# A change to a kernel

A Trainium2 kernel in raw Bass. Each change is traced through the code before it is run; then its result is given, and at the end why.

## The inputs

From the reference program:

~~~python
D_MODEL = 2048
BATCH = 1
SEQ = 256
DEPTH = 4
GRID_W = 64
CTX_LEN = 256
N_MIXERS = 3
EPS = 1e-6
F_GROUPS = 4
M_HEADS = 8
M_DQK = D_MODEL // (2 * M_HEADS)
M_DV = D_MODEL // M_HEADS
M_QK = M_HEADS * M_DQK
M_V = M_HEADS * M_DV
M_CHUNK = 64
M_IN = 2 * M_QK + 3 * M_V + 4 * M_HEADS
A_HEADS = 16
A_KV = 4
A_HD = 128
A_GROUP = A_HEADS // A_KV
A_Q = A_HEADS * A_HD
A_KVW = A_KV * A_HD
A_IN = 2 * A_Q + 2 * A_KVW
A_BLOCK = 128
A_ROT_AXIS = A_HD // 2
ROPE_THETA = 10000.0
N_FNET = (DEPTH + 2) // 3
N_MLSTM = (DEPTH + 1) // 3
N_ATTN = DEPTH // 3
DEPTH_2 = 1
N_HEADS = 16
HEAD_DIM = 64
N_KV = 4
HEADS_PER_KV = N_HEADS // N_KV
ATTN_WIDTH = N_HEADS * HEAD_DIM
KV_WIDTH = N_KV * HEAD_DIM
N_NSA_BRANCHES = 3
CMP_BLOCK = 32
CMP_STRIDE = 16
CMP_HIDDEN = 4 * HEAD_DIM
SEL_BLOCK = 64
N_SEL = 16
N_FORCED_LOCAL = 2
WINDOW = 512
Q_CHUNK = 32
FORCE_BONUS = 1e4
NEG_INF = -1e30
ROPE_THETA_2 = 500000.0
ROPE_DIM = HEAD_DIM // 4
HEAD_OUT_WIDTH = D_MODEL // N_HEADS
def setup_inputs(seed=0):
    out = dict(first_inputs(seed))
    for name, value in second_inputs(seed + 1).items():
        if name != "x":
            out[name + "_2"] = value
    return out
def setup_inputs(seed=0):
    import zlib
    import numpy as np
    out = dict(_drawn_inputs(seed))
    spreads = {}
    factors = {'norm_g': 3.314,
     'mlstm_hn': 8.0,
     'attn_qn': 8.0,
     'attn_kn': 8.0,
     'q_norm_g_2': 8.0,
     'k_norm_cmp_g_2': 8.0,
     'k_norm_slc_g_2': 8.0,
     'k_norm_swa_g_2': 8.0,
     'cmp_pos_emb_k_2': 8.0,
     'cmp_pos_emb_v_2': 6.128,
     'b_router_group_2': 8.0,
     'b_router_expert_2': 5.835}
    for name, (base, spread) in spreads.items():
        noise = np.random.default_rng([zlib.crc32(name.encode()), seed]).standard_normal(out[name].shape)
        drawn = base * np.exp(spread * noise) if base else spread * noise
        out[name] = __import__('jax').numpy.asarray(drawn.astype(out[name].dtype))
    for name, factor in factors.items():
        out[name] = (out[name] * factor).astype(out[name].dtype)
    return out
~~~

## The kernel

This version passes the check below. Parts that the changes do not touch are left out, as marked.

~~~python
import itertools
import numpy as np
import concourse.bass as bass
from concourse import mybir
from contextlib import ExitStack
F32 = mybir.dt.float32
I32 = mybir.dt.int32
F32R = mybir.dt.float32r
BF16 = mybir.dt.bfloat16
ALU = mybir.AluOpType
ACT = mybir.ActivationFunctionType
AX = mybir.AxisListType.X
# ... lines 13 to 25 left out
GC = GP // 4
# ... lines 27 to 32 left out
    def up(self, sig, *names):
        sig.n += sig.step
        for name in names:
            self.now.setdefault(name, []).append((sig.sem, sig.n))
        return sig.sem, sig.step
    def at(self, *names):
        return [t for name in names for t in self.known[name]] if self.known else []
# ... lines 40 to 47 left out
    def wait_ge(self, *tokens):
        for group in tokens:
            for sem, value in group:
                if value > self.seen.get(id(sem), 0):
                    self.seen[id(sem)] = value
                    self.engine.wait_ge(sem, value)
# ... lines 54 to 61 left out
def _program(nc, I, out, stack):
# ... lines 63 to 81 left out
    ARR = sb("ARR", [128, NAR], F32R)
    MOD = sb("MOD", [128, 4, 48, 2])
    ADAB = sb("ADAB", [128, 4, 48])
# ... lines 85 to 88 left out
    SML = sb("SML", [128, 640])
# ... lines 90 to 96 left out
    mm_done, hi_done, act_done = sig("mm_done"), sig("hi_done"), sig("act_done")
# ... lines 98 to 112 left out
    L = Ledger()
    place = {}
# ... lines 115 to 125 left out
        at = [0]
# ... lines 127 to 144 left out
    M_P = [cv(1536) for _ in range(2)]
    M_E2 = cv(512)
    M_VH, M_VL = (ARR[:, at:at + 1032].rearrange("p (t n) -> p t n", t=4) for at in (2048, 11784))
    M_PH = [ARR[:, 8712 + 1536 * d:10248 + 1536 * d] for d in range(2)]
    M_PL = [ARR[:, 5128 + 1536 * d:6664 + 1536 * d] for d in range(2)]
    M_IG, M_LF = M_P[0][:, 0:512], M_P[0][:, 512:1024]
    M_C, M_ONE = M_CS[0:104, 0:512], M_CS[0:104, 512:552]
    M_CU, M_MX, M_E1 = M_P[0][:, 1024:1536], M_P[1][:, 0:512], M_P[1][:, 512:1024]
    M_ACOL = SML[:, 0:160].rearrange("p (t r) -> p t r", t=4)
    M_ECOL = SML[:, 160:320].rearrange("p (t r) -> p t r", t=4)
    M_GB, M_HN = SML[:, 320:321], SML[:, 321:337]
    M_ST = [SML[:, 340 + 16 * i:356 + 16 * i] for i in range(4)]
    M_PC = [0, 512, 1024, 1280]
    M_USED = {(0, 0): (0, 512), (0, 1): (0, 512), (1, 0): (128, 512), (1, 1): (0, 512),
              (2, 0): (0, 256), (2, 1): (0, 128), (3, 0): (128, 256), (3, 1): (0, 256)}
    def m_span(k, d):
        a, b = M_USED[k, d]
        return slice(M_PC[k] + a, M_PC[k] + b), slice(a, b)
    M_KEYS = {0: ([0], [0, 1]), 1: ([0, 1], [1]), 2: ([0, 1, 2], [0, 1, 2, 3]), 3: ([0, 1, 2, 3], [0, 1, 3])}
    cv = carver()
    A_VT = cv(2048, "p (t n) -> p t n", t=4)
    cv(2048)
    A_KH, A_KL = (ARR[:, at:at + 2048].rearrange("p (g n) -> p g n", g=4) for at in (2048, 8192))
    A_QH, A_QL = (ARR[:, at:at + 512].rearrange("p (h n) -> p h n", h=2) for at in (10240, 10752))
    A_PM = [cv(1024, "p (t n) -> p t n", t=2) for _ in range(2)]
    A_PT = [cv(1024, "p (s n) -> p s n", s=4) for _ in range(2)]
    A_RAW = A_PM[1].rearrange("p t n -> p (t n)")
    A_TAB = A_PM[0].rearrange("p t n -> p (t n)")
    A_COS, A_SIN = (A_RAW[:, 256 * i:256 * i + 256].rearrange("p (t n) -> p t n", t=2) for i in range(2))
    A_GAIN = [A_RAW[:, 512 + 128 * i:640 + 128 * i].rearrange("p (t n) -> p t n", t=1) for i in range(4)]
    A_CQ, A_SQ = (SML[:, 256 * i:256 * i + 256].rearrange("p (t n) -> p t n", t=2) for i in range(2))
# ... lines 176 to 182 left out
    A_QS = [SML[:, 512 + 4 * i:516 + 4 * i] for i in range(2)]
    A_ST = [[SML[:, 520 + 8 * i + 4 * tb:524 + 8 * i + 4 * tb] for tb in range(2)] for i in range(2)]
    A_KS = SML[:, 536:552]
# ... lines 186 to 202 left out
    N_PS = [[N_PM[:, 0:256].rearrange("p (r n) -> p r n", r=2), N_PM[:, 512:1024].rearrange("p (r n) -> p r n", r=2)],
# ... lines 204 to 208 left out
    N_KC, N_VC = SML[:, 0:60], SML[:, 60:316].rearrange("p (g d) -> p g d", g=4)
    N_KN, N_PSC = SML[:, 316:320], SML[:, 320:336]
    N_GT = SML[:, 336:432].rearrange("p (t n) -> p t n", t=2)
    N_ST = [SML[:, 432 + 16 * i:448 + 16 * i] for i in range(8)]
# ... lines 213 to 221 left out
    N_SS = [SML[:, 496 + 16 * u:512 + 16 * u] for u in range(3)]
    N_GR = SML[:, 60:252]
# ... lines 224 to 233 left out
    GN = SML[:, 592:640]
    GE, GG = SML[:, 560:576], SML[:, 576:592]
# ... lines 236 to 240 left out
    E_RT, E_R, E_R2 = SML[:, 8:10], SML[:, 10:12], SML[:, 12:14]
    E_LA, E_LB = (M_CS[:, a:a + 12].rearrange("p (t n k) -> p t n k", t=2, n=3) for a in (288, 300))
    E_ORD = SML[:, 96:112].bitcast(I32)
    E_LT = SML[:, 128:168].rearrange("p (t n) -> p t n", t=2)
    E_C = SML[:, 168:521]
    E_RB, E_IDX4, E_IDX16, E_J, E_E32 = E_C[:, 0:20], E_C[:, 20:24], E_C[:, 24:40], E_C[:, 40:56], E_C[:, 56:72]
    E_D480, E_T32, E_BEFORE, E_TOK = E_C[:, 72:88], E_C[:, 88:95], E_C[:, 95:351], E_C[:, 351:353]
    E_SL = SML[:, 521:545].rearrange("p (b n) -> p b n", b=8)
# ... lines 249 to 272 left out
    def tile_of(u, j):
        return landing(u, slice(j, j + 1)).rearrange("p j a n -> p (j a) n" if u == 2 else "p j n -> p (j n)")
# ... lines 275 to 286 left out
        at = 256 * (1 - half) + 32 * (j % 8)
# ... lines 288 to 328 left out
    c2 = SML[:, 0:32]
    S2Q = AR[:, 8204:8718]
    S2 = S2Q[:, 2:514].rearrange("p (k n) -> p k n", n=32)[:, :, 0:2]
    SEL = SML[:, 64:68]
# ... lines 333 to 338 left out
        at = sum(map(len, LATER.values()))
# ... lines 340 to 372 left out
    def tensor_program(e):
# ... lines 374 to 405 left out
        def three(ps, job, wh, wl, c, cols, last=15):
# ... lines 407 to 448 left out
        def first_piece(tag, c0, banks, weight, block, ready, last):
            for c in (c0, c0 + 1):
                for m, ps in enumerate(banks):
                    w.wait_ge(L.at(*ready(c, m)))
                    for part in (0, 1):
                        e.matmul(ps, *weight(part, c - c0, m, block(HH_, c, m)), start=c == 0 and part == 0, stop=False)
            for c in (c0, c0 + 1):
                w.wait_ge(L.at(("h", tag, c)))
                for m, ps in enumerate(banks):
                    i = e.matmul(ps, *weight(0, c - c0, m, block(HL_, c, m)), start=False, stop=c == last)
            return i
        def kproject(tag, jobs, sources, cols, ready="h", between=()):
# ... lines 461 to 463 left out
            def columns(q, s, ms):
# ... lines 465 to 853 left out
        def mlstm():
# ... lines 855 to 871 left out
            i.then_inc(*L.up(mm_done, ("full", ("gt",))))
            for h in range(8):
# ... lines 874 to 876 left out
                for d in range(2):
# ... lines 878 to 880 left out
                    e.matmul(ps[:], M_ONE[:, row:row + 1].to_broadcast([104, 128]), M_C, start=True,
                             stop=True).then_inc(*L.up(mm_done, ("full", ("cb", h, d))))
                for k in range(4):
                    c0 = 0 if k < 2 else 256
# ... lines 885 to 889 left out
                    e.matmul(o, M_QL[:, 1, t], M_QH[:, 0, c0:512], start=False, stop=True).then_inc(
# ... lines 891 to 899 left out
                for tb in range(4):
                    for d in range(2):
                        ps = bank(4 + (2 * tb + d) % 4, ("pv", h, tb, d))
                        ks = M_KEYS[tb][d]
                        for m, k in enumerate(ks):
                            c = M_PC[k] + 128 * tb - (0 if k < 2 else 256)
                            ph, pl = M_PH[d][:, c:c + 128], M_PL[d][:, c:c + 128]
# ... lines 907 to 910 left out
                        i.then_inc(*L.up(mm_done, ("full", ("pv", h, tb, d)), ("p_used", h), ("v_used", h)))
# ... lines 912 to 922 left out
        def attn():
# ... lines 924 to 956 left out
            def values(h):
                g = slice(128 * (h // 4), 128 * (h // 4) + 128)
                ps = wrk(("ao", h))
                w.wait_ge(L.at(("pt", h), ("av", "e")))
# ... lines 961 to 996 left out
                def at():
                    turn_keys(g)
                    turn_keys(g + 1)
# ... lines 1000 to 1006 left out
        def nsa():
# ... lines 1008 to 1093 left out
            fill = N_FILL()
# ... lines 1095 to 1342 left out
    def scalar_program(e):
# ... lines 1344 to 1356 left out
        def cut_to(n):
            while cut[0] < min(n, len(plan["split"])):
# ... lines 1359 to 1363 left out
                e.activation(part_of(WH, s), place_of(plan["slot"][p])[:, 0:width(s)], ACT.Copy, scale=1.0).then_inc(
# ... lines 1365 to 1372 left out
        def root(tag, n):
# ... lines 1374 to 1377 left out
            e.activation(RT[:, 0:n // 128], ps[:, 0:n // 128], ACT.Sqrt, bias=EPSC[:], scale=1.0 / 2048).then_inc(
                *L.up(act_done, ("root", tag), *([] if tag == 3 else [("free", ("stat", tag))])))
            if tag == 3:
                e.activation(RT[:, 2:4], ps[:, 2:4], ACT.Sqrt, bias=EPSS[:], scale=1.0 / 2048).then_inc(
                    *L.up(act_done, ("root", tag), ("free", ("stat", tag))))
        def half_root(tag, part):
            w.wait_ge(L.at(("full", ("stat", tag, part)), ("table", tag)))
            e.activation(RT[:, 2 * part:2 * part + 2], place[("stat", tag, part)][:, 0:2], ACT.Sqrt, bias=EPSC[:],
# ... lines 1386 to 1394 left out
        def shifted(tag, j, i, cols, free):
# ... lines 1396 to 1400 left out
            e.activation(HH_[:, j, a:b], mo, ACT.Identity, bias=sh, scale=1.0).then_inc(
                *L.up(act_done, ("hh", tag, m)))
            if on_pool(cols, j, v):
                w.wait_ge(L.last(act_done))
                e.activation(mo, mo, ACT.Identity, bias=sh, scale=1.0).then_inc(*L.up(act_done, ("mo2", tag, m)))
        def split_norm(tag, before):
            def high(j, part):
                shifted(tag, j, part, ALL, [("full", ("out", before, 15, part))])
            def last_square(part, ready):
                w.wait_ge(L.at(("sum", before, 13), ready))
                t = slice(256 * part, 256 * part + 256)
# ... lines 1412 to 1433 left out
        def first_norm():
# ... lines 1435 to 1440 left out
            for u in range(8):
# ... lines 1442 to 1447 left out
                for j in (2 * u, 2 * u + 1):
                    if j == 1:
                        w.wait_ge(L.at(("full", ("rs", "x0")), ("mo", 0, 1)))
                        e.activation(RS, place[("rs", "x0")][:], ACT.Copy, scale=1.0).then_inc(
# ... lines 1452 to 1454 left out
                    for i, ((a, b), v) in enumerate(segments(ALL)):
                        w.wait_ge(L.at(("mo", 0, 2 * j + i), mod(0, 0, j)))
                        e.activation(HH_[:, j, a:b], MOR[(2 * j + i) % 4], ACT.Identity, bias=MOD[:, 0, j, v:v + 1],
# ... lines 1458 to 1481 left out
        def split_y(tag, n, cols, free):
            a, b = cols
            w.wait_ge(L.at(("y", tag, n)), L.at(*free))
            e.activation(HH_[:, n, a:b], YT[:, n, a:b], ACT.Copy, scale=1.0).then_inc(
                *L.up(act_done, ("yh", tag, n)))
        def outproject(tag, sq, free):
            w.wait_ge(L.at(*free))
            lag = 1
            for n in range(NB + lag):
# ... lines 1491 to 1504 left out
                if tag == "nsa" and n == NB:
                    w.wait_ge(L.at(("full", ("stat", "nsa"))), L.last(act_done))
                    e.activation(E_RT, place[("stat", "nsa")][:, 0:2], ACT.Sqrt, bias=EPSC[:], scale=1.0 / 2048).then_inc(
# ... lines 1508 to 1510 left out
        def rows_out(j):
            w.wait_ge(L.at(("full", ("tx", j)), ("full", ("po", 15))))
            e.activation(TX[:, :, 128 * j:128 * j + 128], place[("tx", j)][:, 0:256].rearrange("p (t n) -> p t n", t=2),
                         ACT.Copy, scale=1.0).then_inc(*L.up(act_done, ("rowx", j), ("free", ("tx", j))))
            e.activation(HH_[:, j, 0:256], place[("tx", j)][:, 0:256], ACT.Copy, scale=1.0).then_inc(
# ... lines 1516 to 1520 left out
        def adap_row(c):
# ... lines 1522 to 1525 left out
            e.activation(rows_of(c), place[("adr", c)][:, 0:32 * GP], ACT.Copy, scale=1.0).then_inc(
                *L.up(act_done, ("adrow", c), ("free", ("adr", c))))
        def first_row(b):
            w.wait_ge(L.at(("full", ("adr", 0, b))))
            e.activation(rows_of(0)[:, 128 * b:128 * b + 128], place[("adr", 0, b)][:, 0:128], ACT.Copy, scale=1.0).then_inc(
                *L.up(act_done, ("adrow", 0, b), ("free", ("adr", 0, b))))
        def odds(tag, g, tb):
# ... lines 1533 to 1535 left out
            e.activation(s[:, 0:1], ps[:, 0:1], ACT.Copy, scale=1.0).then_inc(*L.up(act_done, ("ab", tag, g)))
            e.activation(d, ps[:, 256:512], ACT.Copy, scale=1.0).then_inc(
                *L.up(act_done, ("ab", tag, g), ("odds", tag, g, tb)))
        w.wait_ge(L.at("c2"))
        e.activation(SML[:, 32:64], c2, ACT.Tanh, scale=0.5).then_inc(*L.up(act_done, "tc2"))
        w.wait_ge(L.at("const"))
        e.activation(SML[:, 68:69], EPSC[:], ACT.Sqrt, scale=1.0).then_inc(*L.up(act_done))
        def spread_in(v, q):
            w.wait_ge(L.at(("full", ("sc", v, q))))
            e.activation(SCB[:, v, 512 * q:512 * q + 512], place[("sc", v, q)][:], ACT.Copy, scale=1.0).then_inc(
# ... lines 1546 to 1551 left out
        def fnet(tag, before, jj, cols, free):
# ... lines 1553 to 1565 left out
            for kind, n in F_ORDER(tag):
# ... lines 1567 to 1571 left out
                elif kind == "mix":
                    for i in range(2):
# ... lines 1574 to 1578 left out
                        e.activation(F_Q[i][:, 0:ns, 1:128], ps[:, 0:256 * ns].rearrange("p (s t) -> p s t", s=ns)[:, :, 129:256],
                                     ACT.Copy, scale=MSK[:] if i == 0 else 1.0).then_inc(
                            *L.up(act_done, ("odd", tag, n, i)))
                elif kind == "gate":
# ... lines 1583 to 1588 left out
                    if in_halves(job):
                        w.wait_ge(L.at(("full", job)), L.at(*free))
                        e.activation(F_TMP[n % 2][:, 256:512], place[job][:, 256:512], ACT.Copy, scale=1.0).then_inc(
# ... lines 1592 to 1601 left out
            if tag == 3:
                w.wait_ge(L.at("ge2"))
                e.activation(GE, GE, ACT.Sqrt, bias=EPSC[:], scale=1.0).then_inc(*L.up(act_done, "ge"))
# ... lines 1605 to 1608 left out
        def mlstm():
            split_norm(1, 0)
            along(("first", 1))
            r = slice(0, 40)
            ps = place[("m_g",)]
            w.wait_ge(L.at(("full", ("m_g",)), "mlstm"))
            e.activation(M_IG[r], ps[0:40, :], ACT.Identity, bias=M_GB[0:40], scale=1.0).then_inc(
                *L.up(act_done, "m_ig"))
            e.activation(M_LF[r], ps[64:104, :], ACT.Identity, bias=M_GB[64:104], scale=1.0).then_inc(
# ... lines 1618 to 1621 left out
            e.activation(M_E1[r], M_E1[r], ACT.Exp, scale=-1.0).then_inc(*L.up(act_done))
            w.wait_ge(L.last(act_done))
            e.activation(M_E1[r], M_E1[r], ACT.Ln, bias=ONE[r, 0:1], scale=1.0).then_inc(*L.up(act_done, "m_ln"))
            def q_(h):
# ... lines 1626 to 1630 left out
                e.activation(M_QH[:, 0, :], place[("q", h)][:], ACT.Copy, scale=ASC).then_inc(*L.up(act_done, ("qe", h)))
            def k_(h):
# ... lines 1633 to 1637 left out
                e.activation(M_QH[:, 1, :], place[("k", h)][:], ACT.Copy, scale=1.0).then_inc(*L.up(act_done, ("ke", h)))
            def vo(h):
# ... lines 1640 to 1644 left out
                for tb in range(4):
                    e.activation(M_VH[:, tb, 0:256], place[("vo", h, tb)][:, 0:256], ACT.Copy, scale=1.0).then_inc(
# ... lines 1647 to 1652 left out
                if n == 15:
                    for m in range(4):
                        split_y(1, m, ALL, [("full", ("z", 15))])
                gate(("z", n), 512, M_E2, [("ysq", 7)] if n == 15 else [("gated", 1, n - 1)] if n % 2 else
                     [("ysq", n // 2 - 1)] if n else [])
            q_(0)
            k_(0)
            z_(0)
            cut_to(plan[("vo", 0)][0] + 6)
# ... lines 1662 to 1673 stand in the diff
                        w.wait_ge(L.at(("pp", h, k, d)))
                        e.activation(M_PH[d][:, at], M_P[d][:, at], ACT.Copy, scale=1.0).then_inc(
                            *L.up(act_done, ("ph", h, k, d)))
                    if k == 0 and h:
                        z_(2 * h)
                    elif k == 1 and h < 7:
                        z_(2 * h + 1)
                    elif k == 2 and h < 7:
                        q_(h + 1)
                    elif k == 3 and h < 7:
                        k_(h + 1)
                if h:
                    w.wait_ge(L.at(("hh_used", h - 1)))
                for tb in range(4):
                    w.wait_ge(L.at(("pvs", h, tb, 0)))
                    e.activation(M_HH[:, tb, :], place[("pv", h, tb, 0)][:, 0:256], ACT.Copy,
# ... lines 1690 to 1699 left out
                e.activation(s[:, 8:12], s[:, 4:8], ACT.Sqrt, bias=EPSC[:], scale=1.0 / 256).then_inc(
                    *L.up(act_done, ("yr", h)))
                w.wait_ge(L.at(("yi", h)))
                for tb in range(4):
                    e.activation(M_HH[:, tb, :], M_HH[:, tb, :], ACT.Copy, scale=s[:, 8 + tb:9 + tb]).then_inc(
# ... lines 1705 to 1712 left out
        def attn():
# ... lines 1714 to 1729 left out
            e.activation(A_KS, A_KS, ACT.Sqrt, bias=EPSC[:], scale=1.0 / 128).then_inc(*L.up(act_done, "ks"))
            def scaled_keys(tbs):
                w.wait_ge(L.at("kscale"))
                for tb in tbs:
                    w.wait_ge(L.at(("kroped", tb)))
                    for g in range(4):
                        k = A_KN[tb][:, 128 * g:128 * g + 128]
                        e.activation(k, k, ACT.Copy, scale=A_KS[:, 4 * tb + g:4 * tb + g + 1]).then_inc(
                            *L.up(act_done, ("kn", tb)))
            def turned_keys(g):
                w.wait_ge(L.at(("full", ("kt", g))))
                e.activation(A_KH[:, g, :], place[("kt", g)][:], ACT.Copy, scale=1.0).then_inc(*L.up(act_done, ("akh", g)))
# ... lines 1742 to 1755 left out
            def root_of(j):
                w.wait_ge(L.at(("qsum", j)))
                e.activation(A_QS[j % 2], A_QS[j % 2], ACT.Sqrt, bias=EPSQ[:], scale=1.0).then_inc(
                    *L.up(act_done, ("qroot", j)))
            def turned_queries(j):
# ... lines 1761 to 1763 left out
                e.activation(A_QH, place[("qt", j)].rearrange("p (h n) -> p h n", h=2), ACT.Copy, scale=1.0).then_inc(
                    *L.up(act_done, ("aqh", j)))
            def exponentials(h):
                if h >= 2:
                    w.wait_ge(L.at(("pm_used", h - 2)))
                for tb in range(2):
# ... lines 1770 to 1772 left out
                    e.activation(A_PM[h % 2][:, tb, :], place[("as", h, tb)][:], ACT.Exp, bias=s[:, 1:2],
                                 scale=A_QS[h // 2 % 2][:, n:n + 1], accum_out=s[:, 2:3]).then_inc(
                        *L.up(act_done, ("ax", h, tb), ("free", ("as", h, tb))))
            def turned(h):
# ... lines 1777 to 1779 left out
                e.activation(A_PT[h % 2][:, 2:4, :], place[("at", h, 1)].rearrange("p (s n) -> p s n", s=2), ACT.Copy,
                             scale=1.0).then_inc(*L.up(act_done, ("pt", h), ("free", ("at", h, 1))))
            def head(h):
                w.wait_ge(L.at(("full", ("yt", h))))
                e.activation(HH_[:, h, 0:256], place[("yt", h)][:, 0:256], ACT.Copy, scale=0.5).then_inc(
# ... lines 1785 to 1836 left out
        def gainnorm(tag, before, dst, free):
            root(before, 256)
            cut_to(plan["first"][tag] + NP - 1)
            for j in range(NB):
# ... lines 1841 to 1844 left out
                e.activation(dst(j), MOR[j % 4][:, 0:256], ACT.Copy, scale=1.0).then_inc(
                    *L.up(act_done, ("hh", tag, j)))
        def nsa():
            gainnorm("nsa", 3, lambda j: HH_[:, j, 256:512], [("full", ("out", 3, 15))])
            def rope_in(job, src, gain, free, n=256, ends=()):
                w.wait_ge(L.at("nsa_c"), L.at(*free))
                e.activation(N_SQ[:, 0:n], src, ACT.Square, scale=1.0).then_inc(*L.up(act_done, ("sq", *job)))
                e.activation(N_QG[:, 0:n], src, ACT.Copy, scale=gain).then_inc(
                    *L.up(act_done, ("qg", *job), *ends))
            def rope_root(job, n=256):
                w.wait_ge(L.at(("full", ("r1", *job))))
                e.activation(N_RQ[:, 0:n], place[("r1", *job)][:, 0:n], ACT.Sqrt, bias=EPSC[:],
# ... lines 1857 to 1863 left out
            def roots(u):
                w.wait_ge(L.at(("ss", u, 0), ("ss", u, 1)))
                e.activation(N_SS[u], N_SS[u], ACT.Sqrt, bias=EPSC[:], scale=1.0 / 64).then_inc(
                    *L.up(act_done, ("nr", u)))
            def turned_heads(u):
                w.wait_ge(L.at(("full", ("nq", u, 0))))
                e.activation(N_QB[:, 4 * u:4 * u + 2, :], place[("nq", u, 0)].rearrange("p (n t) -> p n t", n=2), ACT.Copy,
# ... lines 1871 to 1883 left out
            def hidden_in(i, hb):
                w.wait_ge(L.at(("full", ("hid", i, hb))))
                e.activation(N_ST[2 * i + hb][:, 0:1], place[("hid", i, hb)][:, 60:61], ACT.Copy, scale=1.0).then_inc(
# ... lines 1887 to 1891 left out
            for u, job in ((0, ("n_q", 1)), (1, ("n_k",)), (2, ("n_v",))):
                s0 = plan[job][0]
                for q in range(7):
# ... lines 1895 to 1899 left out
                    if q == 6:
                        if u < 2:
                            turned_heads(u)
                        else:
                            w.wait_ge(L.at(("full", ("nk", 0)), ("t2", 0)))
                            e.activation(N_KR[0], place[("nk", 0)].rearrange("p (g t) -> p g t", g=2), ACT.Copy,
# ... lines 1906 to 1910 left out
            e.activation(N_PW[0][:, 0:60], place[("kc2",)][:, 0:60], ACT.Copy, scale=0.5).then_inc(
# ... lines 1912 to 1926 left out
            def merge(n, way):
# ... lines 1928 to 1931 left out
                if in_halves(job):
                    e.activation(o, place[job][:, 256:512], ACT.Copy, scale=1.0).then_inc(*L.up(act_done, ("half", job)))
# ... lines 1934 to 1939 left out
            def pool_out(n):
# ... lines 1941 to 1943 left out
                e.activation(N_QG, place[("po", n)][:, 0:256], ACT.Copy, scale=N_PSC[:, n:n + 1]).then_inc(
                    *L.up(act_done, ("pox", n), ("free", ("po", n))))
            fill = N_FILL()
            def go(n):
                for _ in range(n):
                    if fill:
                        kind, *x = fill.pop(0)
# ... lines 1951 to 1958 left out
            e.activation(SML[0:15, 60:316], place[("vc2",)][0:15, 0:256], ACT.Copy, scale=0.5).then_inc(
                *L.up(act_done, "n_vc", ("free", ("vc2",))))
            for tb in range(2):
                go(2)
                w.wait_ge(L.at(("cmx", tb)))
                e.activation(N_CMP[:, tb, :], N_CMP[:, tb, :], ACT.Exp, scale=ISC).then_inc(
                    *L.up(act_done, ("cme", tb)))
            def exponentials(p):
                for i in range(2):
                    h = 2 * p + i
                    for tb in range(2):
# ... lines 1970 to 1973 left out
                        for br in range(2):
                            e.activation(P[:, br, :], P[:, br, :], ACT.Exp, bias=s[:, 2 + br:3 + br], scale=ISC,
# ... lines 1976 to 2001 left out
        def moe():
# ... lines 2003 to 2009 left out
            def first_exp():
# ... lines 2011 to 2014 left out
                e.activation(E_S[:, 92:94], E_S[:, 94:96], ACT.Exp, scale=1.0).then_inc(*L.up(act_done, "e_exp"))
# ... lines 2016 to 2019 left out
            def copies(u, which):
                for j in which:
# ... lines 2022 to 2028 left out
                    e.activation(out, source, ACT.Copy, scale=1.0).then_inc(
# ... lines 2030 to 2038 left out
            def high_out(q, b):
# ... lines 2040 to 2043 left out
                e.activation(out_at(q, b)[0], place[("slots_out", q, b)][:, 0:256], ACT.Copy, scale=1.0).then_inc(
# ... lines 2045 to 2079 left out
    def vector_program(e):
# ... lines 2081 to 2086 left out
        def tt(o, a, b, op, *names):
            e.tensor_tensor(o, a, b, op).then_inc(*done(*names))
        def ts(o, a, s1, s2, op0, op1, *names):
            e.tensor_scalar(o, a, s1, s2, op0, op1).then_inc(*done(*names))
# ... lines 2091 to 2094 left out
        def copy(o, a, *names):
            e.tensor_copy(o, a).then_inc(*done(*names))
# ... lines 2097 to 2101 left out
        def cut_to(n):
            while cut[0] < min(n, len(plan["split"])):
# ... lines 2104 to 2107 left out
                e.tensor_tensor(part_of(WL, s), place_of(plan["slot"][plan["split"][s]])[:, 0:width(s)],
                                part_of(WH, s).bitcast(F32), ALU.subtract).then_inc(
# ... lines 2110 to 2167 left out
        def mod_of(c):
            l, g = divmod(c, N1)
            turned = place[("adt", c)][:, 0:GP].rearrange("p (b j) -> p b j", j=4)
            bias = lambda b: ADAB[:, l, b].rearrange("p (b a) -> p b a", a=1).to_broadcast([128, GC, 2])
# ... lines 2172 to 2283 left out
        def split_norm(tag, before):
# ... lines 2285 to 2295 left out
            def low():
                j, part = late.pop(0)
                m, t = 2 * j + part, slice(256 * part, 256 * part + 256)
                w.wait_ge(L.at(("hh", tag, m)))
                stt(HL_[:, j, t], MOR[m % 4], MOD[:, tag, j, 1 - part:2 - part], HHF[:, j, t], ALU.add, ALU.subtract,
# ... lines 2301 to 2329 left out
        def split_y(tag, n, cols):
            a, b = cols
            w.wait_ge(L.at(("yh", tag, n)))
            tt(HL_[:, n, a:b], YT[:, n, a:b], HHF[:, n, a:b], ALU.subtract, ("ys", tag, n))
        def square_sum(tag, n):
            w.wait_ge(L.at(("sq", tag, n)), L.last(dve_done))
            r, x = (RS, SQR[n % 2]) if tag in ("x0", 0, 1, 3) else (RA, SQR[n % 2][:, 0:256])
            if n == 0:
                copy(r, x, ("sum", tag, n))
            else:
                tt(r, r, x, ALU.add, ("sum", tag, n))
        def low_rows(j):
            w.wait_ge(L.at(("rhi", j)))
            tt(HL_[:, j, 0:256], place[("tx", j)][:, 0:256], HHF[:, j, 0:256], ALU.subtract, ("rowl", j), ("free", ("tx", j)))
        def outproject(tag, cols):
# ... lines 2345 to 2347 left out
            for n in range(NB):
# ... lines 2349 to 2390 left out
                if tag == "nsa" and n == 12:
                    w.wait_ge(L.at("moe"))
                    copy(E_ONE, ONE[:])
                    copy(E_UPP, JUNK[:, 640:768], "moe_r")
# ... lines 2395 to 2412 left out
        stt(SML[:, 32:64], SML[:, 32:64], 1.0, c2, ALU.add, ALU.mult)
        w.wait_ge(L.last(dve_done), L.at("const"))
        scaled(S2, SML[:, 32:64].rearrange("p (k v) -> p k v", v=2), 0.5, ALU.mult, "s2")
        for n in range(NB - 1):
            square_sum("x0", n)
        for v, q in ((0, 0), (0, 2), (1, 0)):
            w.wait_ge(L.at(("full", ("sc", v, q))))
            copy(SCB[:, v, 512 * q:512 * q + 512], place[("sc", v, q)][:], ("scb", v, q), ("free", ("sc", v, q)))
        w.wait_ge(L.last(dve_done), L.at("const", "first"))
        def fnet(tag, before, jj, cols):
# ... lines 2423 to 2438 left out
            def apart(g):
                for i in range(2):
# ... lines 2441 to 2444 left out
                    if i == 0:
                        tt(F_SD[i][:, 0, 0:ns, :], even, q, ALU.add)
                        tt(F_SD[i][:, 1, 0:ns, :], even, q, ALU.subtract, *names)
# ... lines 2448 to 2451 left out
            def mul(n):
# ... lines 2453 to 2458 left out
                if b >= 2:
                    q = F_Q[1][0:1, 0:ns, :]
                    names = [("sp", tag, g), ("free", ("mid", tag, g))] if b == 3 else []
                    tt(near[0:1], mid, q, ALU.subtract if b == 2 else ALU.add)
                    tt(far[0:1], mid, q, ALU.add if b == 2 else ALU.subtract, *names)
# ... lines 2464 to 2509 left out
        def mlstm():
# ... lines 2511 to 2514 left out
            r = slice(0, 40)
            for at in range(0, 552, 128):
                n = min(128, 552 - at)
                tt(M_CS[:, at:at + n], ONE[:, 0:n], ONE[:, 0:n], ALU.subtract)
            w.wait_ge(L.last(dve_done))
            copy(M_ONE[r], IDN[r, 0:40])
            copy(M_ONE[64:104], IDN[r, 0:40])
# ... lines 2522 to 2526 left out
            tt(M_LF[r], M_LF[r], M_E1[r], ALU.subtract)
# ... lines 2528 to 2541 left out
            tt(M_E1[r], M_CU[r], M_MX[r], ALU.subtract)
            tt(M_IG[r], M_IG[r], M_CU[r], ALU.subtract, "m_a")
            w.wait_ge(L.last(dve_done))
            copy(M_C[r], M_E1[r])
            w.wait_ge(L.last(dve_done))
            tt(M_C[64:104], M_E1[r], M_C[r].bitcast(F32), ALU.subtract, "m_c")
# ... lines 2548 to 2560 left out
            def vo(h):
# ... lines 2562 to 2565 left out
                else:
                    one = ONE[:, 0:8].rearrange("p (t n) -> p t n", t=4)
                    copy(M_VH[:, :, 256:258], one)
                    tt(M_VL[:, :, 256:258], one, one, ALU.subtract)
                for tb in range(4):
                    w.wait_ge(L.at(("vh", h, tb), ("oe", h, tb)))
                    tt(M_VL[:, tb, 0:256], place[("vo", h, tb)][:, 0:256], M_VH[:, tb, 0:256].bitcast(F32), ALU.subtract,
# ... lines 2573 to 2577 left out
            def q_low(h):
                w.wait_ge(L.at(("qe", h)))
                stt(M_QL[:, 0, :], place[("q", h)][:], ASC, M_QH[:, 0, :].bitcast(F32), ALU.mult, ALU.subtract, ("ql", h),
                    ("free", ("q", h)))
            def k_low(h):
                w.wait_ge(L.at(("ke", h)))
                tt(M_QL[:, 1, :], place[("k", h)][:], M_QH[:, 1, :].bitcast(F32), ALU.subtract, ("kl", h),
                   ("free", ("k", h)))
            q_low(0)
            k_low(0)
            z_(0)
# ... lines 2589 to 2607 stand in the diff
                        w.wait_ge(L.at(("ph", h, k, d)))
                        tt(M_PL[d][:, at], M_P[d][:, at], M_PH[d][:, at].bitcast(F32), ALU.subtract, ("p", h, k, d))
                for k in range(4):
                    if k:
                        lows(k - 1)
                    for d in range(2):
                        at, s = m_span(k, d)
                        p = M_P[d][:, at]
                        w.wait_ge(L.at(("pa", h, k, d), ("full", ("S", h, k))))
                        tt(p, p, place[("S", h, k)][:, s], ALU.mult, ("pp", h, k, d), ("free", ("S", h, k)))
                    if k == 0 and h:
                        z_(2 * h)
                    elif k == 1 and h < 7:
                        z_(2 * h + 1)
                    elif k == 2 and h < 7:
                        along(("q", h + 1))
                        bg(2)
                    elif k == 3 and h < 7:
                        along(("k", h + 1))
                        q_low(h + 1)
                lows(3)
                if h < 7:
# ... lines 2630 to 2665 left out
        def attn():
# ... lines 2667 to 2683 left out
            for q in range(8):
                cut_to(s0 + q + NP)
                if q == 0:
                    for tb in range(4):
                        copy(A_VT[:, tb, :], place[("av", tb)][:], ("av", "e"), ("free", ("av", tb)))
# ... lines 2689 to 2715 left out
            def low_keys(g):
                w.wait_ge(L.at(("akh", g)))
                tt(A_KL[:, g, :], place[("kt", g)][:], A_KH[:, g, :].bitcast(F32), ALU.subtract, ("akl", g),
                   ("free", ("kt", g)))
            def low_queries(j):
                w.wait_ge(L.at(("aqh", j)))
                tt(A_QL, place[("qt", j)].rearrange("p (h n) -> p h n", h=2), A_QH.bitcast(F32), ALU.subtract, ("aql", j),
# ... lines 2723 to 2743 left out
            def turned(h):
# ... lines 2745 to 2751 left out
                copy(A_PT[h % 2][:, 0:2, :], place[("at", h, 0)].rearrange("p (s n) -> p s n", s=2), ("pt", h),
                     ("free", ("at", h, 0)))
            def values(h):
# ... lines 2755 to 2757 left out
                for tb in range(2):
                    t = slice(128 * tb, 128 * tb + 128)
# ... lines 2760 to 2762 left out
            def head(h):
                w.wait_ge(L.at(("yh", 2, h)))
                stt(HL_[:, h, 0:256], place[("yt", h)][:, 0:256], 0.5, HHF[:, h, 0:256], ALU.mult, ALU.subtract,
# ... lines 2766 to 2825 left out
        def gainnorm(tag, before, gain, dst):
# ... lines 2827 to 2829 left out
            def low(j):
                if j % 2 == 0:
                    w.wait_ge(L.at(("hh", tag, j)))
                    hi, lo = dst(j)
                    tt(lo, MOR[j % 4], hi, ALU.subtract, ("h", tag, j), ("hm", tag, j))
# ... lines 2835 to 2851 left out
        def nsa():
# ... lines 2853 to 2858 left out
            def angles():
                w.wait_ge(L.at("pos", "nsa_c"))
                copy(N_PF, N_PI)
# ... lines 2862 to 2868 left out
                copy(N_KF, N_KI)
# ... lines 2870 to 2873 left out
                ts(N_RR, N_RR, PI_F, -PI_F, ALU.min, ALU.max, "rr")
            def tables():
                w.wait_ge(L.at("sin", "cos"))
                c, s = (x[:, 0:32].rearrange("p (t n) -> p t n", t=2) for x in (N_COS, N_SIN))
                copy(N_TC[:, 0, :, :], c)
                scaled(N_TC[:, 1, :, 0:8], s[:, :, 0:8], -1.0, ALU.mult)
                copy(N_TC[:, 1, :, 8:16], s[:, :, 8:16])
                for g in range(4):
                    copy(N_CC[0][:, g, :], N_COS[:, 32:47])
                    copy(N_CC[1][:, g, :], N_SIN[:, 32:47], "ccs")
            def by_64(ap):
                return ap.rearrange("p (h n) -> p h n", n=64)
            def sums(u, job):
                if u:
                    w.wait_ge(L.at(("qn_used", u - 1)))
                for tb in range(2):
# ... lines 2890 to 2895 left out
                    else:
                        for br in range(2):
                            gain = N_GR[:, 64 + 64 * br:128 + 64 * br].rearrange("p (a n) -> p a n", a=1)
                            b = slice(256 * br, 256 * br + 256)
# ... lines 2900 to 3041 left out
            fill = N_FILL()
# ... lines 3043 to 3091 left out
            def masked(p, i):
                h = 2 * p + i
                w.wait_ge(L.at(("np_used", h - 2) if p else ("qn_used", 2)))
                for tb in range(2):
# ... lines 3096 to 3098 left out
                    pp, s = N_PS[i][tb], N_ST[(2 * h + tb) % 8]
# ... lines 3100 to 3103 left out
                    e.reduce_max(s[:, 0:2], pp, AX).then_inc(*done())
                    w.wait_ge(L.last(dve_done))
                    scaled(s[:, 2:4], s[:, 0:2], -ISC, ALU.mult, ("nm", h, tb))
            def normed(p, i):
                h = 2 * p + i
                for tb in range(2):
                    pp, s = N_PS[i][tb], N_ST[(2 * h + tb) % 8]
# ... lines 3111 to 3132 left out
            for p in range(8):
                for i in range(2):
# ... lines 3135 to 3137 left out
                    copy(T[:, 2, :], B[:, 0:256], ("npt", h), ("free", ("nb", h)))
                    copy(T[0:15, 3, :], B[0:15, 256:512], ("npt", h), ("free", ("nb", h)))
# ... lines 3140 to 3168 left out
        def moe():
# ... lines 3170 to 3199 left out
            ts(off, group, 1e30, -1e30, ALU.mult, ALU.add)
# ... lines 3201 to 3251 left out
            copy(E_ORD, order_in, "ord")
# ... lines 3253 to 3260 left out
            for half, s in ((0, slot_of), (1, slot_on)):
                n = slice(512 * half, 512 * half + 512)
# ... lines 3263 to 3273 left out
            def late_0():
                negative, apart = E_S[:, 88:90], E_S[:, 94:96]
                scaled(negative, group_top.rearrange("p t n -> p (t n)"), -1.0, ALU.mult, "e_log")
                tt(apart, second_top.rearrange("p t n -> p (t n)"), first_top.rearrange("p t n -> p (t n)"), ALU.subtract, "e_log")
                tt(E_R2, E_R, E_R, ALU.mult)
            def late_1():
# ... lines 3280 to 3291 left out
                copy(mixed[:, :, 2], E_TOK)
# ... lines 3293 to 3295 left out
                tt(apart, part, mixed[:, :, 1], ALU.subtract)
                copy(E_LA[:, :, :, 0], mixed)
                then()
                copy(E_LB[:, :, 1, 0], apart)
                tt(E_LA[:, :, :, 1], mixed, E_LA[:, :, :, 0].bitcast(F32), ALU.subtract, "e_late")
                then()
                tt(E_LB[:, :, 1, 1], apart, E_LB[:, :, 1, 0].bitcast(F32), ALU.subtract, "e_late")
            def scales(half):
                w.wait_ge(L.at(("full", ("e_late", half))))
                b = slice(4 * half, 4 * half + 4)
# ... lines 3306 to 3314 left out
            def copies(u, which):
                for j in which:
# ... lines 3317 to 3323 left out
                    copy(out, source, ("e_dyn", u, j), ("e_copied", u))
# ... lines 3325 to 3330 left out
            def hidden_in(half):
                w.wait_ge(L.at(("full", ("e_ht", half, 1))))
                copy(E_HT[:, 1, 512 * half:512 * half + 512], place[("e_ht", half, 1)][:], ("e_hs", half), ("free", ("e_ht", half, 1)))
            def low_out(q, b):
                w.wait_ge(L.at(("out_high", q, b)))
                high, low = out_at(q, b)
                tt(low, place[("slots_out", q, b)][:, 0:256], high.bitcast(F32), ALU.subtract, ("out_low", q, b), ("free", ("slots_out", q, b)))
# ... lines 3338 to 3342 left out
            def add_last(u):
# ... lines 3344 to 3347 left out
                else:
                    copy(E_SUM, place[("e_last", u)][:], *names)
# ... lines 3350 to 3389 left out
    def gpsimd_program(e):
# ... lines 3391 to 3396 left out
        def modnorm(tag, cols):
            segs = segments(cols)
            for j in range(NB):
                if on_pool(cols, j, 0):
                    m = len(segs) * j + len(segs) - 1
                    w.wait_ge(L.at(("mo2", tag, m)))
                    e.tensor_tensor(HL_[:, j, 256:512], MOR[m % 4], HHF[:, j, 256:512], ALU.subtract).then_inc(
# ... lines 3404 to 3415 left out
        e.tensor_scalar(NMSK[:], MSK[:], -1.0, 0.0, ALU.mult, ALU.add).then_inc(*done("const"))
        w.wait_ge(L.at(("adap_used", 15)))
        load("gains", (GN, "gains"))
        load("ct0", (F_CT, "dft_t"))
        load("mlstm", (M_GB, "m_bg"), (M_HN, "m_hn"))
        def mlstm():
            modnorm(1, ALL)
            def vo(h):
                w.wait_ge(L.at(("oe", h)))
                e.tensor_scalar(M_O[:], M_O[:], 0.5, 0.5, ALU.mult, ALU.add).then_inc(*done(("oe2", h)))
            vo(0)
            for h in range(8):
                for k in range(4):
                    g0 = 128 * k - (0 if k < 2 else 256)
                    for d in range(2):
                        pd = M_P[d][:, M_PC[k] + g0:M_PC[k] + g0 + 128]
                        sg = 1 if d == 0 else -1
                        w.wait_ge(L.at(("pe", h, k, d)))
                        e.affine_select(out=pd, in_=pd, compare_op=ALU.is_ge, fill=0.0, base=0,
                                        pattern=[[sg, 128]], channel_multiplier=-sg).then_inc(
                            *done(("pa", h, k, d)))
                if h < 7:
                    vo(h + 1)
        def attn():
            w.wait_ge(L.at(("x", 1, 15)))
            load("attn", (A_RAW[:, 0:256], "cos1"), (A_RAW[:, 256:512], "sin1"), (A_RAW[:, 512:1024], "qkn"))
            modnorm(2, ALL)
        def gainnorm(tag, dst):
            for j in range(1, NB, 2):
                w.wait_ge(L.at(("hh", tag, j)))
                hi, lo = dst(j)
                e.tensor_tensor(lo, MOR[j % 4], hi, ALU.subtract).then_inc(*done(("h", tag, j), ("hm", tag, j)))
        def nsa():
# ... lines 3449 to 3456 left out
            for i in range(2):
                w.wait_ge(L.at(("kr", i)))
                for par in range(2):
                    p = slice(64 * par, 64 * par + 64)
# ... lines 3461 to 3475 left out
            def pool(n):
# ... lines 3477 to 3488 left out
                e.tensor_tensor(N_PL[:, n, :], cur[:, 16:272], u[:, 16:272], ALU.subtract).then_inc(
# ... lines 3490 to 3509 left out
    def sync_program(e):
        w = Once(e)
        at = [plan["split"][plan["first"][3]], 0]
        passed = set()
        def load_expert(u, i):
            w.wait_ge(L.at(*dead_before(u)))
            source = I["e_w"][8 * u + i]
            if u == 2:
                k = slice(4 * (i % 4), 4 * (i % 4) + 4)
                place, source = E_XS[:, i // 4, k, 256:512], source.rearrange("p (j n) -> p j n", n=256)
            else:
                place, source = landing(u, slice(2 * i, 2 * i + 2)), source.rearrange("p (j n) -> p j n", n=512)
# ... lines 3522 to 3553 left out
        for kind, *x in plan["sp"]:
# ... lines 3555 to 3564 left out
            elif kind == "rows":
                q = slice(512 * x[0], 512 * x[0] + 512)
# ... lines 3567 to 3663 left out
def _constants():
# ... lines 3665 to 3675 left out
    ph = 2 * np.pi * (np.outer(t, t) % 256) / 256
    ct, st = np.cos(ph) / 32, np.sin(ph) / 32
# ... lines 3678 to 3706 left out
    full = np.zeros((128, 128))
# ... lines 3708 to 3757 left out
    for at, src in ((0, 0), (64, 8), (32, 16), (96, 24)):
# ... lines 3759 to 3777 left out
    at = [0]
# ... lines 3779 to 3830 left out
~~~

## The check

Each version is built for the chip and then run in the instruction-level simulator with its race detector on. The run must end, and the outputs must be finite and agree with the reference within bounds. A version can fail by a data race, a semaphore race, a deadlock, NaN or inf, wrong values, a read of memory that it has not written, or a refusal by the build. The simulator fills memory that was never written with NaN and refuses most reads of bytes that still belong to an earlier tile. The race detector takes semaphore waits and drains, with what follows from them, as order. Queue order serves between TensorE's matmuls and transposes, except in the row-tile case below; on another engine it does not order a compute instruction's write after an earlier compute instruction's read, whatever the distance. It also counts as data races, when nothing orders them, two engines on one PSUM bank and 32-partition quadrant, reads included; two matmuls from different row tiles of one tiling mode into one bank and quadrant; and two Pool instructions in which different Q7 cores both read or both write the same 16 partitions, the cores being counted from each operand's start partition. A wait on an engine's compute instruction covers its earlier compute instructions. Most reads of SBUF or PSUM bytes last written under another tensor's name are refused, padding included.

## Change 1, to the kernel above

~~~diff
--- before.py
+++ after.py
@@ -1662,12 +1662,18 @@
             w.wait_ge(L.at("m_c", "m_a"))
             e.activation(M_MX[r], M_MX[r], ACT.Exp, scale=-1.0).then_inc(*L.up(act_done, "m_e"))
             vo(0)
+            w.wait_ge(L.at("columns"))
             for h in range(8):
+                if h:
+                    w.wait_ge(L.at(("p_used", h - 1)))
                 for k in range(4):
+                    c0 = 0 if k < 2 else 256
                     for d in range(2):
-                        p = M_P[d][:, m_span(k, d)[0]]
-                        w.wait_ge(L.at(("pt", h, k, d)))
-                        e.activation(p, p, ACT.Exp, scale=1.0).then_inc(*L.up(act_done, ("pe", h, k, d)))
+                        at, (a, b) = m_span(k, d)[0], M_USED[k, d]
+                        w.wait_ge(L.at(("full", ("cb", h, d))))
+                        e.activation(M_P[d][:, at], place[("cb", h, d)][:, c0 + a:c0 + b], ACT.Exp,
+                                     bias=M_ACOL[:, k, 32 * d + h:32 * d + h + 1], scale=1.0).then_inc(
+                            *L.up(act_done, ("pe", h, k, d), *([("free", ("cb", h, d))] if k == 3 else [])))
                 for k in range(4):
                     for d in range(2):
                         at = m_span(k, d)[0]
@@ -2589,19 +2595,9 @@
             along_vo(0, 3)
             vo(0)
             w.wait_ge(L.at(("full", ("gt",))))
-            copy(SML[:, 0:320], place[("gt",)][:, 0:320], ("free", ("gt",)))
+            copy(SML[:, 0:320], place[("gt",)][:, 0:320], "columns", ("free", ("gt",)))
             w.wait_ge(L.last(dve_done))
             for h in range(8):
-                w.wait_ge(L.at(*(("full", ("cb", h, d)) for d in range(2))))
-                if h:
-                    w.wait_ge(L.at(("p_used", h - 1)))
-                for k in range(4):
-                    c0 = 0 if k < 2 else 256
-                    for d in range(2):
-                        at, (a, b) = m_span(k, d)[0], M_USED[k, d]
-                        p = M_P[d][:, at]
-                        ts(p, place[("cb", h, d)][:, c0 + a:c0 + b], M_ACOL[:, k, 32 * d + h:32 * d + h + 1], 0.0,
-                           ALU.add, ALU.min, ("pt", h, k, d), *([("free", ("cb", h, d))] if k == 3 else []))
                 def lows(k):
                     for d in range(2):
                         at = m_span(k, d)[0]
~~~

### Trace

1. The hunks in order.
   - Scalar program: adds a wait on "columns". For each head h ≥ 1 it adds a wait on ("p_used", h-1). The in-place Exp on M_P becomes an Exp from PSUM place[("cb", h, d)] with bias M_ACOL[:, k, 32*d+h]. It now signals ("free", ("cb", h, d)) at k = 3.
   - Vector program: the gt copy gains the name "columns". The waits on both cb banks and on p_used are removed, and so is the `ts` (add column, then min with 0.0) that signalled "pt".

2. Is the new operand form legal? The input is a PSUM fp32 bank, the output is M_P, which the scalar engine already wrote, and the bias is a [128,1] fp32 column of SML. The Trainium skill's ScalarE page gives func(scale*in + bias), with a per-partition pointer allowed for bias. With scale 1.0 this is exp(cb + acol). The widths match: for (k,d) = (0,0), c0 = 0 and the columns are 0:512, 512 in and 512 out. For (1,0) they are 128:512, 384 wide, and m_span gives 640:1024. For (2,1), c0 = 256 and (0,128) give source 256:384 and destination 1024:1152. For (3,1), the source is 256:512 and the destination 1280:1536. Shapes and bounds hold.

3. Who writes M_ACOL before the first read? `copy(SML[:, 0:320], place[("gt",)][:, 0:320], "columns", ...)` does, and the scalar queue has `w.wait_ge(L.at("columns"))` before h = 0. Column 32*d+h is at most 39 of the 40 in each tb slot. The read is ordered after the write.

4. What did M_P hold at h = 0? M_IG, M_LF and M_CU lie in M_P[0], and M_MX and M_E1 in M_P[1]. The last vector readers (`copy(M_C[r], M_E1[r])`, `tt(M_C[64:104], ...)`) come before the "columns" copy on the same engine, and a wait on an engine's compute instruction covers its earlier compute instructions. The tensor readers that form gt finished before `L.at(("full", ("gt",)))`, which the vector engine awaited before the copy. The cb matmuls read M_CS. Scalar Exp over M_MX was the scalar engine's own; its token ("m_e") feeds gt in lines left out. Even without those, gt's content needs it, and the earlier vector write had the same dependence through gt. The first overwrite has its chain.

5. Later heads, h = 1. M_P is read by `tt(M_PL[d][:, at], M_P[d][:, at], M_PH..., "subtract")`, which signals ("p", 0, k, d). The pv matmuls read PL and signal p_used(0) for each tb and d. Keys used: tb3 d0 takes 0,1,2,3; tb2 d1 takes 0,1,2,3. So every (k,d) has a consumer. The matmuls' own waits are in lines left out, but they read the M_PL written by that instruction. The scalar engine waits for all p_used(0) tokens before its first write, and the Pool and vector accesses come earlier in the same chain. At h = 7 the wait is on p_used(6), the same form.

6. Does the vector engine lose an order with its removed p_used wait? It writes M_PL after ("ph", h, k, d). The scalar engine issues that after ("pp", h, k, d) and after its own p_used wait, so M_PL's overwrite stays behind the pv matmuls. Its product on p waits for ("pa", h, k, d), from Pool, which waits for ("pe", ...). The full-cb waits go with the removed block, and no other printed vector line there reads cb.

7. Can the PSUM bank be reused or collide? Each cb result fills a 512-column bank. Only the scalar engine now reads it, after ("full", ("cb", h, d)). It is freed at the k = 3 Exp, after k = 0, 1 and 2 on the same engine; the token covers those. Bank assignment is in lines left out, but the release name is unchanged.

8. Is there a cycle? The scalar engine at head h waits for p_used(h-1), but at the end of h-1 it had already waited for ("pvs", h-1, tb, ...), which come from the pv results. The cb matmuls need m_c and free banks. The scalar Exps precede all the z_, q_ and k_ calls inside that head's iteration. At h = 0, "columns" needs vector vo(0), which needs the scalar vo(0) outputs; that call stands before the wait. The old ("pt", 0, ...) wait came after the same copy. No loop appears.

9. Is any "pt" consumer left? The printed scalar wait on ("pt", h, k, d) is gone with its producer. The attention stage uses ("pt", h) with a two-part key, a different name. No other scalar or Pool line shown waits on the four-part one.

10. Values: does dropping `ALU.min` with 0.0 matter? The exponent is (ig_s - cu_s) + (cu_t - mx_t). For allowed pairs the running maximum should keep it at or below 0 up to rounding, so the clamp changes at most a last-digit excess. For forbidden pairs the cumulative gate difference has the wrong sign, and the exponent can be positive. In diagonal blocks Pool's `affine_select(... fill=0.0 ...)` replaces those entries before the product. The span covers up to 127 log-forget steps.

11. Is every forbidden block masked? M_USED against M_KEYS: (0,0) serves tb0..3, (1,0) tb1..3, (2,0) tb2,3, (3,0) tb3, (1,1) tb0..3, (2,1) tb2, (3,1) tb2,3. But (0,1) spans 0:512 while key 0 with d = 1 is used by tb 0, 2 and 3 only. Columns 128:256 are computed and unmasked, and no pv matmul reads them. Their exponent carries up to 255 steps of -lf. Above about 88.7 the fp32 Exp is inf, PH is inf, and PL = inf - inf = NaN. A mean log-forget near -0.35 or stronger would do that. With a forget bias of several units the mean is near -0.05, giving about 13 and a harmless finite number.

12. The gate weights and biases come from `_drawn_inputs`, which is left out. `factors` does not scale a gate bias. So overflow is possible but not shown, and even then no output is touched. Only a finiteness test on intermediate results would catch it.

13. Weighing. Ordering closes: the riskiest new access is the scalar overwrite of M_P, closed by `w.wait_ge(L.at(("p_used", h - 1)))` and, for the first head, by "columns". The one open risk is inf in the forbidden (0,1) columns 128:256 or under the triangle, dependent on gate strength. The forecast is a pass, with inf on the way as the main alternative.

Verdict before the run: it passes the check (chance of passing: 66 in 100).

### Result

The version produced NaN or inf.

~~~text
NonfiniteError: dt.float32@PS5_set:[[512, 128], [1, 512]]_acted has 430 nonfinite elements, 0.6561279296875%
~~~

## Trying a fix

Step 11 found it: without `ALU.min`, Exp overflows on forbidden pairs. The message's 430 nonfinite elements are 0.656% of PS5_set's 128 by 512 activation, the full width of (0,0), (0,1) or (1,1). The head and direction are not named. The clamp must precede Exp.

~~~diff
--- before.py
+++ after.py
@@ -1672,7 +1672,11 @@
                         at, (a, b) = m_span(k, d)[0], M_USED[k, d]
                         w.wait_ge(L.at(("full", ("cb", h, d))))
-                        e.activation(M_P[d][:, at], place[("cb", h, d)][:, c0 + a:c0 + b], ACT.Exp,
-                                     bias=M_ACOL[:, k, 32 * d + h:32 * d + h + 1], scale=1.0).then_inc(
-                            *L.up(act_done, ("pe", h, k, d), *([("free", ("cb", h, d))] if k == 3 else [])))
+                        e.activation(M_P[d][:, at], place[("cb", h, d)][:, c0 + a:c0 + b], ACT.Relu,
+                                     bias=M_ACOL[:, k, 32 * d + h:32 * d + h + 1], scale=-1.0).then_inc(
+                            *L.up(act_done, ("pt", h, k, d), *([("free", ("cb", h, d))] if k == 3 else [])))
+                    for d in range(2):
+                        p = M_P[d][:, m_span(k, d)[0]]
+                        w.wait_ge(L.at(("pt", h, k, d)))
+                        e.activation(p, p, ACT.Exp, scale=-1.0).then_inc(*L.up(act_done, ("pe", h, k, d)))
                 for k in range(4):
                     for d in range(2):
@@ -2596,5 +2600,6 @@
             vo(0)
             w.wait_ge(L.at(("full", ("gt",))))
-            copy(SML[:, 0:320], place[("gt",)][:, 0:320], "columns", ("free", ("gt",)))
+            scaled(SML[:, 0:160], place[("gt",)][:, 0:160], -1.0, ALU.mult)
+            copy(SML[:, 160:320], place[("gt",)][:, 160:320], "columns", ("free", ("gt",)))
             w.wait_ge(L.last(dve_done))
             for h in range(8):
~~~

With M_ACOL negated, Relu gives max(0, -(cb + acol)), and Exp at scale -1.0 gives exp(min(cb + acol, 0)), the old value, never above 1. The scalar engine keeps the work, and the "pt" token orders the in-place Exp after Relu. The risks are a left-out reader of M_ACOL expecting the old sign, and 64 more increments of act_done. Both look unlikely, since columns 160:320 keep their sign, so a pass is expected. Chance of passing: 86 in 100.

The patched version passed the check.

The pass confirms that capping the exponent on the scalar engine cures the overflow (the patched version was not run on a chip). It gives up the direct Exp from PSUM, as each span now takes a Relu and an in-place Exp. "The clamp must precede Exp" is too strong: masking the diagonal before Exp with a large negative fill, and leaving columns 128:256 of (0, 1) out of the Exp and of the steps after it, should also serve. That no left-out line needs M_ACOL's old sign was a guess.

## Why change 1 failed

The rule is the check's: a version fails by "NaN or inf", and the message shows that the simulator applies this to an instruction's intermediate result too. Before the change, the `ts` with `ALU.add, ALU.min` and 0.0 let no exponent above zero reach the in-place Exp. Pool's `affine_select` with `fill=0.0` was no protection, since it waits for "pe" and so acts only after the Exp.

On a chip the outputs would likely survive (not run): `M_KEYS` gives key block 0 with d = 1 no use at tb = 1, and diagonal infs are replaced by the select before the product. By the code, the checker alone objects.

The trace in hindsight. Steps 10 and 11 reached the mechanism, and step 11 even the likeliest columns, 128:256 of (0, 1), though the message does not name the pair. The error came in weighing it. Step 11 supposed "a forget bias of several units" and a mean near -0.05; nothing printed supports either figure. Its own threshold, 88.7 over 255 steps, about 0.35 per step, is a modest gate strength and was left untested.

Step 12 then said "even then no output is touched. Only a finiteness test on intermediate results would catch it", as if such a test were doubtful. The check requires finite outputs and also lists "NaN or inf" among the failures without limiting it to outputs, so harmlessness to the output closes nothing.

The printed removal of `ALU.min` against 0.0 was the evidence: on allowed pairs it changes at most rounding, so its real work was on forbidden pairs. The patched run reported no race or deadlock.

To carry over. When a change drops a clamp before an Exp whose mask is applied afterwards, bound the exponent over every computed element, including blocks no matmul reads. Under this check an unused inf in an activation's result already fails.
